# A change to a kernel

A Trainium2 kernel in Tile. Each change is traced through the code before it is run; then its result is given, and at the end why.

## The inputs

From the reference program:

~~~python
D_MODEL = 1024
BATCH = 1
SEQ = 512
DEPTH = 2
GROUP_WIDTH = D_MODEL // 4
MIX_WIDTH = 4 * GROUP_WIDTH
FOX_HEADS = 4
FOX_HEAD_DIM = GROUP_WIDTH // FOX_HEADS
Q_BLOCK = 128
GLA_HEADS = 4
GLA_DV = GROUP_WIDTH // GLA_HEADS
GLA_DK = GLA_DV // 2
GLA_GATE_RANK = 16
GLA_GATE_TAU = 16.0
GLA_CHUNK = 64
MLA_HEADS = 4
MLA_NOPE_DIM = 64
MLA_ROPE_DIM = 32
MLA_V_DIM = GROUP_WIDTH // MLA_HEADS
MLA_Q_LORA = 256
MLA_KV_LORA = 128
ROPE_THETA = 10000.0
SSM_D_INNER = GROUP_WIDTH
SSM_HEAD_DIM = 64
SSM_HEADS = SSM_D_INNER // SSM_HEAD_DIM
SSM_GROUPS = 2
SSM_STATE = 128
SSM_CONV = 4
SSM_CHUNK = 128
SSM_CONV_DIM = SSM_D_INNER + 2 * SSM_GROUPS * SSM_STATE
FFN_HIDDEN = -(-8 * D_MODEL // (3 * 256)) * 256
EPS = 1e-6
IN_COLS = sum(IN_SPLITS)
kernel_name = "hybrid_fox_gla_mla_ssd_block"
~~~

The reference program's inputs, by name, type and shape:

~~~text
x: float32 [1, 512, 1024]
positions: int32 [1, 512]
norm1: float32 [2, 1024]
w_in: float32 [2, 1024, 3000]
fox_f_bias: float32 [2, 4]
gla_gate_w2: float32 [2, 16, 128]
gla_gate_b: float32 [2, 128]
gla_out_norm: float32 [2, 64]
mla_q_norm: float32 [2, 256]
mla_w_uq: float32 [2, 256, 384]
mla_kv_norm: float32 [2, 128]
mla_w_ukv: float32 [2, 128, 512]
ssm_conv_w: float32 [2, 4, 768]
ssm_conv_b: float32 [2, 768]
ssm_dt_bias: float32 [2, 4]
ssm_A_log: float32 [2, 4]
ssm_D: float32 [2, 4]
ssm_norm: float32 [2, 256]
w_out: float32 [2, 1024, 1024]
norm2: float32 [2, 1024]
w_gate: float32 [2, 1024, 2816]
w_up: float32 [2, 1024, 2816]
w_down: float32 [2, 2816, 1024]
final_norm: float32 [1024]
~~~

## The kernel

This version passes the check below. Parts that the changes do not touch are left out, as marked.

~~~python
import numpy as np
import concourse.bass as bass
import concourse.tile as tile
from concourse import mybir
AF = mybir.ActivationFunctionType
ALU = mybir.AluOpType
F32 = mybir.dt.float32
F32R = mybir.dt.float32r
I32 = mybir.dt.int32
PSUM = bass.MemoryType.PSUM
P = 128
T = 512
NB = T // P
D = 1024
KC = D // P
HID = 2816
HC = HID // P
EPS = 1e-6
FQ, FK, FV, FF = 0, 256, 512, 768
GQ, GK, GV, GR, GG = 772, 900, 1028, 1284, 1540
MCQ, MCKV, MKR = 1556, 1812, 1940
SZ, SXBC, SDT = 1972, 2228, 2996
NEG = -1.0e30
TAU = 16.0
AHEAD = 2
RAWS, PARTS = 2, 3
LOOKAHEAD = 2
RATE_F, RATE_M, RATE_S, RATE_G = 2, 2, 1, 2
WARM = 7
FIRST = """T0 T1 N0 A0 T2 N1 P00 B0 T3 N2 P01 Y0 P02 N3 T4 P03 A1 Y1 T5 P10 B1 N4 P11 P12 X2 P13 N5 Q0 T6 P04 P14 Q1 Q2
X3 N6 P05 P15 T7 Q3 Q4 W2 X4 N7 P06 P16 Q5 X5 Q6 P07 P17 Q7 X6 X7 W3 R0"""
ORDERED = lambda nc: {mybir.EngineType.PE, mybir.EngineType.DVE, mybir.EngineType.Activation}
FRONT_COLS = (GR, GR + 128, SZ, SZ + 128) + tuple(SXBC + 128 * j for j in range(6))
RINGS = dict(a=8, b=8, c=8, l=8, rg=2, m=2, gv=2, fv=2, as_=2, at=2, g=4, f=6)
ACT_SET = "natural_log_exp_and_others"
HID_PARTS = ((0, 8), (8, 15), (15, 22))
def _rope_inv():
    return np.float32(10000.0) ** (-(np.arange(16, dtype=np.float32) / np.float32(16.0)))
def _consts():
    c = np.zeros((P, 2), np.float32)
    d = np.arange(P) % 32
    c[:, 0] = _rope_inv()[d % 16]
    c[:, 1] = np.where(d < 16, -1.0, 1.0)
    return c
def _pieces():
    full = 6.283185307179586476925286766559
    rest, out = full, []
    for bits in (8, 8, 8, 24):
        m, e = np.frexp(rest)
        q = np.floor(m * 2.0 ** bits) / 2.0 ** bits * 2.0 ** e
        out.append(float(np.float32(q)))
        rest = rest - out[-1]
    return out
def trunk(tc, I, out, depth=2, dbg=None):
    nc = tc.nc
    PE, V, S, G = nc.tensor, nc.vector, nc.scalar, nc.gpsimd
    def blk(i, n=P):
        return slice(i * n, (i + 1) * n)
    from contextlib import ExitStack
    with ExitStack() as es:
        pool = lambda name, bufs=1, **k: es.enter_context(tc.tile_pool(name=name, bufs=bufs, **k))
        cp = pool("const")
        xp = pool("resid")
        ap = pool("act", bufs=8)
        wp = pool("weights", bufs=3)
        sp = pool("small", bufs=1)
        mp = pool("mix", bufs=1)
        pj = pool("psum_proj", bufs=2, space=PSUM)
        pm = pool("psum_mix", bufs=4, space=PSUM)
        pa = pool("psum_acc", bufs=2, space=PSUM)
        def ps_proj(name):
            return pj.tile([P, T], F32, tag="pj", name=name)
        def ps_mix(name):
            return pm.tile([P, T], F32, tag="pm", name=name)
        def ps_acc(name):
            return pa.tile([P, T], F32, tag="pa", name=name)
        def tmp(tag, name, cols=T, dt=F32, parts=P):
            return mp.tile([parts, cols], dt, tag=tag, bufs=RINGS[tag], name=name)
        xb = []
        def load_x(n):
            for k in range(len(xb), n):
                t = tmp("a", f"x_{k}")
                nc.sync.dma_start(t.rearrange("p (b c) -> p b c", b=NB),
                                  I["x"][0].rearrange("(b p) c -> p b c", p=P)[:, :, blk(k)])
                xb.append(t)
# ... lines 86 to 88 left out
        pcn = cp.tile([P, 16], F32, name="pcn")
        pcv = cp.tile([P, 98], F32, name="pcv")
        col = lambda i: pcn[:, i:i + 1] if i < 16 else pcv[:, i - 16:i - 15]
        ones = cp.tile([P, P], F32, name="ones")
        V.memset(ones, 1.0)
        onec = ones[:, 0:1]
        ident = cp.tile([P, P], F32, name="ident")
        G.affine_select(ident, ones, pattern=[[-1, P]], compare_op=ALU.is_equal, fill=0.0, base=0,
                        channel_multiplier=1)
# ... lines 98 to 103 left out
        tri = cp.tile([P, P], F32, name="tri")
        G.affine_select(tri, ones, pattern=[[1, P]], compare_op=ALU.is_ge, fill=0.0, base=0,
                        channel_multiplier=-1)
        zeros = tmp("f", "zeros", P)
        V.memset(zeros, 0.0)
        maskT = cp.tile([P, P], F32, name="maskT")
        G.affine_select(maskT, zeros, pattern=[[1, P]], compare_op=ALU.is_ge, fill=NEG, base=0,
                        channel_multiplier=-1)
        maskA = cp.tile([P, T], F32, name="maskA")
# ... lines 113 to 115 left out
        ones_h = cp.tile([P, P], F32, name="ones_h")
# ... lines 117 to 119 left out
        gmask = cp.tile([P, 64], I32, name="gmask")
        sel = cp.tile([40, 4, P], F32R, name="sel")
        def selectors():
            for half in range(2):
                V.tensor_copy(gmask[blk(half, 64)], tri[blk(half, 64), blk(half, 64)])
            for h in range(4):
                V.tensor_tensor(sel[:, h, :], ident[0:40, 4 + h:5 + h].broadcast_to((40, P)),
                                ident[0:40, 36 + h:37 + h].broadcast_to((40, P)), op=ALU.add)
        def load_vectors():
            prow = tmp("f", "prow", P)
            for r0, src in ((0, I["norm2"].rearrange("l (k p) -> (l k) p", p=P)),
                            (16, I["ssm_conv_w"].rearrange("l t (k p) -> (l t k) p", p=P)),
                            (64, I["ssm_conv_b"].rearrange("l (k p) -> (l k) p", p=P)),
# ... lines 133 to 138 left out
                nc.scalar.dma_start(prow[r0:r0 + n, :], src)
            for half in range(2):
                nc.scalar.dma_start(prow[96:98, blk(half, 64)], I["gla_out_norm"])
            ps = ps_mix("ppv")
            PE.transpose(ps[:, 0:98], prow[0:98], ident[0:98, 0:98])
            V.tensor_copy(pcv, ps[:, 0:98])
        bc = cp.tile([P, 2, 16], F32, name="bc")
        for i, nm in enumerate(("fox_f_bias", "ssm_dt_bias", "ssm_A_log", "ssm_D")):
            nc.gpsimd.dma_start(bc[:, :, 4 * i:4 * i + 4], I[nm].unsqueeze(0).broadcast_to((P, 2, 4)))
        rc = cp.tile([P, 2], F32, name="rc")
        dcol = cp.tile([P, 2, 2], F32, name="dcol")
        gsgn = cp.tile([P, 8], F32, name="gsgn")
        gbias = cp.tile([P, 2, 8], F32, name="gbias")
        gfac = cp.tile([P, 2, 8], F32, name="gfac")
        def gate_constants():
            V.memset(gsgn[:, 0:4], -1.0)
            V.memset(gsgn[:, 4:8], 1.0)
            V.tensor_tensor(gbias, bc[:, :, 0:8], gsgn.unsqueeze(1).broadcast_to((P, 2, 8)), op=ALU.mult)
            V.memset(gfac, -1.0)
            S.activation(gfac[:, :, 4:8], bc[:, :, 8:12], AF.Exp)
            V.tensor_scalar(gfac[:, :, 4:8], gfac[:, :, 4:8], -1.0, None, op0=ALU.mult)
            for c in range(2):
                for hh in range(2):
                    V.tensor_copy(dcol[blk(hh, 64), :, c:c + 1],
                                  bc[blk(hh, 64), :, 12 + 2 * c + hh:13 + 2 * c + hh])
        cs = cp.tile([P, T], F32, name="cs")
        def rope_tables():
            ang, kk, ab = tmp("g", "ang"), tmp("g", "kk"), tmp("g", "ab")
            posi = tmp("g", "posi", T, I32)
            nc.gpsimd.dma_start(posi, I["positions"].broadcast_to((P, T)))
            nc.gpsimd.dma_start(rc, I["rope_const"])
            V.tensor_copy(ang, posi)
            V.tensor_scalar(ang, ang, rc[:, 0:1], None, op0=ALU.mult)
            V.tensor_scalar(kk, ang, float(1.0 / (2.0 * np.pi)), 12582912.0, op0=ALU.mult, op1=ALU.add)
            V.tensor_scalar(kk, kk, -12582912.0, None, op0=ALU.add)
            for c in _pieces():
                V.scalar_tensor_tensor(ang, kk, -c, ang, op0=ALU.mult, op1=ALU.add)
            pi = float(np.nextafter(np.float32(np.pi), np.float32(0)))
            V.tensor_scalar(ang, ang, pi, -pi, op0=ALU.min, op1=ALU.max)
            V.scalar_tensor_tensor(ab, ang, -1.0, ang, op0=ALU.mult, op1=ALU.max)
            V.tensor_scalar(ab, ab, -1.0, float(np.pi / 2), op0=ALU.mult, op1=ALU.add)
            S.activation(cs[64:96], ab[64:96], AF.Sin)
            last = S.activation(cs[96:128], ang[96:128], AF.Sin)
            V.tensor_scalar(cs[96:128], cs[96:128], rc[96:128, 1:2], None, op0=ALU.mult)
            V.memset(cs[0:64], 1.0)
            return last
        class Weights:
            def __init__(self):
                self.queue, self.loaded, self.ready, self.n = [], [], [], 0
            def add(self, load, nk, ncol, pack=None):
                self.queue.append((load, nk, ncol, pack))
            def load(self):
                load, nk, ncol, pack = self.queue.pop(0)
                i, n = self.n, nk * ncol
                self.n += 1
                raw = wp.tile([P, 1024], F32, tag="wr", bufs=RAWS, name=f"wr{i}")
                load(raw[:, :n].rearrange("p (k c) -> p k c", k=nk), raw)
                self.loaded.append((raw, i, nk, ncol, pack))
            def split(self, pieces=1):
                if not self.loaded:
                    self.load()
                raw, i, nk, ncol, pack = self.loaded.pop(0)
                n = nk * ncol
                h, lo = (wp.tile([P, 1024], F32R, tag=f"w{c}", bufs=PARTS, name=f"w{c}{i}") for c in "hl")
                if pack is None:
                    for c in (blk(j, n // pieces) for j in range(pieces)):
                        S.copy(h[:, c], raw[:, c])
                        V.tensor_tensor(lo[:, c], raw[:, c], h.bitcast(F32)[:, c], op=ALU.subtract)
                        yield h, lo
                else:
                    for dst, src in pack:
                        S.copy(dst(h), src(raw))
                        V.tensor_tensor(dst(lo), src(raw), dst(h.bitcast(F32)), op=ALU.subtract)
                    nk, ncol = pack_shape[nk, ncol]
                    n = nk * ncol
                self.ready.append(tuple(t[:, :n].rearrange("p (k c) -> p k c", k=nk) for t in (h, lo)))
            def prefetch(self, n):
                while (self.queue or self.loaded) and len(self.ready) < n:
                    for _ in self.split():
                        pass
            def get(self):
                self.prefetch(AHEAD + 1)
                return self.ready.pop(0)
        W = Weights()
        pack_shape = {(2, 384): (2, 512), (1, 512): (1, 512)}
        def add_block(*srcs):
            nk = sum(s.shape[0] for s in srcs) // P
            def load(v, raw):
                k = 0
                for s in srcs:
                    n = s.shape[0] // P
                    nc.sync.dma_start(v[:, k:k + n, :], s.rearrange("(k p) c -> p k c", p=P))
                    k += n
            W.add(load, nk, srcs[0].shape[1])
        def add_small(l):
            def load(v, raw):
                G.memset(raw, 0.0)
                w = I["w_in"][l].rearrange("(k p) c -> p k c", p=P)
                for dst, src, n in ((0, FF, 4), (4, SDT, 4), (32, GG, 16), (64, MKR, 32), (96, MKR + 16, 16),
                                    (112, MKR, 16)):
                    nc.sync.dma_start(v[:, :, dst:dst + n], w[:, :, src:src + n])
            W.add(load, KC, P)
        def add_mla(l):
            v8 = lambda t, n: t[:, :8 * n].rearrange("p (k c) -> p k c", k=8)
            cut = lambda a, n, w: (lambda t: v8(t, w)[:, :, a:a + n])
            W.add(lambda v, raw: nc.sync.dma_start(v, I["mla_w_uq"][l].rearrange("(k p) c -> p k c", p=P)), 2, 384,
                  [(cut(d0, n, 128), cut(s0, n, 96)) for d0, s0, n in ((0, 0, 96), (96, 80, 16), (112, 64, 16))])
            dst = lambda i: (lambda t: t[:, blk(i, 256)].rearrange("p (h c) -> p h c", h=4))
            src = lambda i: (lambda t: t[:, :512].rearrange("p (h c) -> p h c", h=4)[:, :, blk(i, 64)])
            W.add(lambda v, raw: nc.sync.dma_start(raw[:, :512], I["mla_w_ukv"][l]), 1, 512,
                  [(dst(i), src(i)) for i in range(2)])
        def layer_weights(l):
            win, wout = I["w_in"][l], I["w_out"][l]
            cols = lambda c0: add_block(win[:, c0:c0 + P])
            for c0 in FRONT_COLS[:2]:
                cols(c0)
            add_small(l)
            for c0 in FRONT_COLS[2:] + (FK, FQ):
                cols(c0)
            tok = lambda c0: (add_block(win[0:512, c0:c0 + 256]), add_block(win[512:1024, c0:c0 + 256]))
            tok(FV)
            for c0 in (FK + P, FQ + P, MCKV, MCQ, MCQ + P, GQ, GK):
                cols(c0)
            tok(GV)
            add_mla(l)
            for i in range(4):
                add_block(wout[768:1024, blk(i, 256)], wout[0:256, blk(i, 256)])
            for r0 in (256, 512):
                for i in range(2):
                    add_block(wout[r0:r0 + 256, blk(i, 512)])
            for j0, j1 in HID_PARTS:
                for j in range(j0, j1):
                    add_block(I["w_gate"][l][:, blk(j)])
                    add_block(I["w_up"][l][:, blk(j)])
                for m in range(KC):
                    add_block(I["w_down"][l, j0 * P:j1 * P, blk(m)])
        for l in range(depth):
            layer_weights(l)
        def prod(ps, w, act, c0=0, ks=None, t=slice(0, T)):
            wh, wl = w
            n = len(act) if ks is None else KC
            for k in range(n) if ks is None else ks:
                ah, al = (a[:, t] for a in act[k])
                PE.matmul(ps, lhsT=wh[:, k, c0:c0 + P], rhs=ah, start=k == 0, stop=False)
                PE.matmul(ps, lhsT=wl[:, k, c0:c0 + P], rhs=ah, start=False, stop=False)
                last = PE.matmul(ps, lhsT=wh[:, k, c0:c0 + P], rhs=al, start=False, stop=k == n - 1)
            return last
        def prod_tok(ps, parts, b):
            n = len(parts)
            for k, ((ah, al), wh, wl) in enumerate(parts):
                PE.matmul(ps, lhsT=ah[:, blk(b)], rhs=wh, start=k == 0, stop=False)
                PE.matmul(ps, lhsT=ah[:, blk(b)], rhs=wl, start=False, stop=False)
                PE.matmul(ps, lhsT=al[:, blk(b)], rhs=wh, start=False, stop=k == n - 1)
        def rsqrt(ps, n, tag, name, r=None):
            v, t = tmp(tag, f"{name}v"), tmp(tag, f"{name}t")
            r = tmp(tag, f"{name}r") if r is None else r
            V.tensor_scalar(v, ps, 1.0 / n, EPS, op0=ALU.mult, op1=ALU.add)
            S.activation(t, v, AF.Ln)
            S.activation(r, t, AF.Exp, scale=-0.5)
            S.activation(t, r, AF.Square)
            V.scalar_tensor_tensor(v, t, -0.5, v, op0=ALU.mult, op1=ALU.mult)
            V.scalar_tensor_tensor(r, v, 1.5, r, op0=ALU.add, op1=ALU.mult)
            return r
        def rsqrt_col(src, name, n=NB):
            v, t = (sp.tile([P, n], F32, tag=f"rc{i}", name=f"{name}{i}") for i in "vt")
            r = sp.tile([P, n], F32, tag="rcr", bufs=2, name=f"{name}c")
            V.tensor_scalar(v, src, 1.0 / D, EPS, op0=ALU.mult, op1=ALU.add)
            S.activation(t, v, AF.Ln)
            S.activation(r, t, AF.Exp, scale=-0.5)
            V.tensor_tensor(t, r, r, op=ALU.mult)
            V.scalar_tensor_tensor(v, t, -0.5, v, op0=ALU.mult, op1=ALU.mult)
            V.scalar_tensor_tensor(r, v, 1.5, r, op0=ALU.add, op1=ALU.mult)
            return r
        class Norm:
            def __init__(self, g0, name):
                self.g0, self.name, self.act = g0, name, []
            def chunk(self, k, src=None):
                name, g = self.name, col(self.g0 + k)
                src = xT[k] if src is None else src
                ah = ap.tile([P, T], F32R, tag="ah", name=f"{name}h{k}")
                al = ap.tile([P, T], F32R, tag="al", name=f"{name}l{k}")
                high = S.activation(ah, src, AF.Copy, scale=g)
                V.scalar_tensor_tensor(al, src, g, ah.bitcast(F32), op0=ALU.mult, op1=ALU.subtract)
                self.act.append((ah, al))
                return high
            def square(self, k):
                if k == 0:
                    self.acc = tmp("g", f"{self.name}acc")
                    S.activation(self.acc, xT[k], AF.Square)
                else:
                    sq = tmp("f", f"{self.name}q{k}")
                    S.activation(sq, xT[k], AF.Square)
                    (V if k == KC - 1 else G).tensor_tensor(self.acc, self.acc, sq, op=ALU.add)
            def columns(self):
                self.ps = ps_mix(f"{self.name}ms")
                for b in range(NB):
                    PE.matmul(self.ps[:, b:b + 1], lhsT=self.acc[:, blk(b)], rhs=onec, start=True, stop=True)
                self.col = rsqrt_col(self.ps[:, 0:4], self.name)
            def spread(self):
                dg = tmp("f", f"{self.name}dg")
                V.tensor_tensor(dg.rearrange("p (b t) -> p b t", b=NB), ident.unsqueeze(1).broadcast_to((P, NB, P)),
                                self.col.unsqueeze(2).broadcast_to((P, NB, P)), op=ALU.mult)
                ps = ps_mix(f"{self.name}sp")
                PE.matmul(ps, lhsT=ones, rhs=dg, start=True, stop=True)
                r = sp.tile([P, T], F32, tag="rn", name=f"{self.name}r")
                S.copy(r, ps)
                return r
            def first_two(self, pa_, pb_, split=KC - 1):
                wa, wb = W.get(), W.get()
                for ks in (range(split), range(split, KC)):
                    for ps, w in ((pa_, wa), (pb_, wb)):
                        last = prod(ps, w, self.act, ks=ks)
                with tc.issue_after(last.ins):
                    self.columns()
                return self.spread()
        def mix_tile(name):
            return tmp("m", f"{name}mix")
        def mix_operand(src, name):
            h = ap.tile([P, T], F32R, tag="ah", name=f"{name}mh")
            lo = ap.tile([P, T], F32R, tag="al", name=f"{name}ml")
            S.copy(h, src)
            V.tensor_tensor(lo, src, h.bitcast(F32), op=ALU.subtract)
            return h, lo
        def joint_gates(l, sm, res):
            ps = ps_mix(f"jg{l}")
            for b in range(NB):
                PE.transpose(ps[:, 8 * b:8 * b + 8], sm[0:8, blk(b)], ident[0:8, 0:8])
            j = lambda nm: sp.tile([P, 4, 8], F32, tag=f"j{nm}", name=f"j{nm}{l}")
            f2 = lambda t: t.rearrange("p b c -> p (b c)")
            bcast = lambda t: t.unsqueeze(1).broadcast_to((P, 4, 8))
            y, e, s, s2, p, spl, a, csum, tot = (j(n) for n in ("y", "e", "s", "q", "p", "sp", "a", "cs", "tot"))
            V.tensor_tensor(y, ps[:, 0:32].rearrange("p (b c) -> p b c", b=4), bcast(gsgn), op=ALU.mult)
            V.tensor_tensor(y, y, bcast(gbias[:, l, :]), op=ALU.add)
            V.scalar_tensor_tensor(e, y, -1.0, y, op0=ALU.mult, op1=ALU.max)
            S.activation(e, e, AF.Exp, scale=-1.0)
            V.tensor_scalar(s, e, 2.0, None, op0=ALU.add)
            V.reciprocal(s, s)
            V.tensor_tensor(s, e, s, op=ALU.mult)
            V.tensor_tensor(s2, s, s, op=ALU.mult)
            V.tensor_scalar(p, s2, 2.0 / 17, None, op0=ALU.mult)
            for k in range(7, 0, -1):
                V.scalar_tensor_tensor(p, p, 2.0 / (2 * k + 1), s2, op0=ALU.add, op1=ALU.mult)
# ... lines 381 to 383 left out
            yield
            pc_ = ps_mix(f"jc{l}")
            PE.matmul(pc_[:, 0:32], lhsT=tri, rhs=f2(a), start=True, stop=True)
            PE.matmul(pc_[:, 32:64], lhsT=ones, rhs=f2(a), start=True, stop=True)
            V.tensor_copy(f2(csum), pc_[:, 0:32])
            V.tensor_copy(f2(tot), pc_[:, 32:64])
            pre = sp.tile([P, 3, 4], F32, tag="jpre", name=f"jpre{l}")
# ... lines 391 to 394 left out
            yield
            pr = ps_mix(f"jr{l}")
            for b in range(NB):
                PE.transpose(pr[0:8, blk(b)], csum[:, b, :], ident)
            rows = sm[0:8]
            S.copy(rows, pr[0:8, :])
            rr = sp.tile([40, T], F32R, tag="jrr", name=f"jrr{l}")
# ... lines 402 to 404 left out
            ncs = sp.tile([P, 4, 4], F32, tag="jn", name=f"jn{l}")
            V.tensor_scalar(ncs, csum[:, :, 4:8], -1.0, None, op0=ALU.mult)
            dec = sp.tile([P, 4, 4], F32, tag="jd", name=f"jd{l}")
            V.tensor_tensor(dec, ncs, tot[:, :, 4:8], op=ALU.add)
            res.update(rr=rr, spl=spl, ncs=ncs, dec=dec, tot=tot)
        def ssm(l, fr, g_, res):
# ... lines 411 to 414 left out
            etot = sp.tile([P, 4, 4], F32, tag="jet", name=f"jet{l}")
# ... lines 416 to 487 left out
        def gla_gate(l, sm, res):
            w2 = sp.tile([48, P], F32, tag="w2", name=f"w2{l}")
            nc.gpsimd.dma_start(w2[32:48], I["gla_gate_w2"][l])
            pg = ps_mix(f"gg{l}")
            PE.matmul(pg, lhsT=w2[32:48], rhs=sm[32:48, :], start=True, stop=True)
            b2 = col(92 + l)
            mn, e = tmp("g", f"gmn{l}"), tmp("g", f"ge{l}")
            V.tensor_scalar(mn, pg, b2, 0.0, op0=ALU.add, op1=ALU.min)
            S.activation(e, pg, AF.Abs, bias=b2)
            S.activation(e, e, AF.Exp, scale=-1.0)
            S.activation(e, e, AF.Ln, bias=onec)
            G.tensor_tensor(mn, mn, e, op=ALU.subtract)
            yield
            restart = tmp("g", f"gre{l}")
            G.memset(restart, 1.0)
            G.memset(restart.rearrange("p (c t) -> p c t", c=8)[:, :, 0:1], 0.0)
            Gc = tmp("c", f"gG{l}")
            V.tensor_tensor_scan(Gc, restart, mn, 0.0, op0=ALU.mult, op1=ALU.add)
            res.append(Gc)
        def gla(l, q, k, v, rg, Gc, res):
# ... lines 508 to 516 left out
            eg = sp.tile([P, 8], F32, tag="geg", name=f"geg{l}")
# ... lines 518 to 534 left out
            def roles(h):
                qs, ks = (tmp("a", f"{nm}{l}_{h}", parts=96) for nm in ("gqs", "gks"))
                a = 32 * h
                first = lambda t, a: c8(t[a:a + 32])[:, :, 0:32]
                second = lambda t, a: c8(t[a:a + 32])[:, :, 32:64]
                for t, src, ed, half in ((qs, q, eqd, second), (ks, k, ekd, first)):
                    G.memset(t, 0.0)
                    V.tensor_tensor(half(t, 0), half(src, a), half(e32, a), op=ALU.mult)
                    V.tensor_tensor(first(t, 32), first(src, a), first(ed, a), op=ALU.mult)
                    V.tensor_tensor(second(t, 64), second(src, a), second(ed, a), op=ALU.mult)
                return qs, ks
            st = [None]
            for c in range(7):
# ... lines 548 to 552 left out
                s = mp.tile([P, 64], F32, tag=f"gst{c}", name=f"gst{l}_{c}")
# ... lines 554 to 594 left out
        def attention(l, nm, terms, v, res):
            def front(h, qb):
                n, u = (qb + 1) * P, f"{nm}{l}_{h}_{qb}"
                ps = ps_mix(f"s{u}")
                for i, (q, k, d) in enumerate(terms[h]):
                    PE.matmul(ps[:, :n], lhsT=q[:d, blk(qb)], rhs=k[:d, :n], start=i == 0, stop=i == len(terms[h]) - 1)
                s = tmp("as_", f"as{u}")
                mx = sp.tile([P, 2], F32, tag="amx", bufs=8, name=f"mx{u}")
                V.tensor_tensor_reduce(s[:, :n], ps[:, :n], maskA[:, T - n:], 1.0, 3.0e38, ALU.add, ALU.min,
                                       accum_out=mx[:, 0:1])
                S.activation(s[:, :n], s[:, :n], AF.Exp, scale=-1.0, bias=mx[:, 0:1], accum_out=mx[:, 1:2])
                V.reciprocal(mx[:, 1:2], mx[:, 1:2])
                V.tensor_scalar(s[:, :n], s[:, :n], mx[:, 1:2], None, op0=ALU.mult)
                return s
            def back(h, qb, s, o):
                n, u = (qb + 1) * P, f"{nm}{l}_{h}_{qb}"
                pt = ps_mix(f"pt{u}")
                for kb in range(qb + 1):
                    PE.transpose(pt[:, blk(kb)], s[:, blk(kb)], ident)
                t = tmp("at", f"at{u}")
                S.copy(t[:, :n], pt[:, :n])
                for kb in range(qb + 1):
                    PE.matmul(o[blk(h % 2, 64), blk(qb)], lhsT=v[kb // 2][:, blk(4 * (kb % 2) + h, 64)],
                              rhs=t[:, blk(kb)], start=kb == 0, stop=kb == qb)
            blocks = [(h, qb) for h in range(4) for qb in range(NB)]
            o, held = None, []
            for i in range(len(blocks) + LOOKAHEAD):
                if i < len(blocks):
                    while len(terms) <= blocks[i][0]:
                        yield
                    held.append(front(*blocks[i]))
                if i >= LOOKAHEAD:
                    h, qb = blocks[i - LOOKAHEAD]
                    if (h % 2, qb) == (0, 0):
                        o = ps_acc(f"{nm}o{l}_{h // 2}")
                    back(h, qb, held.pop(0), o)
                    if (h % 2, qb) == (1, NB - 1):
                        res.append(mix_operand(o, f"{nm}{l}_{h // 2}"))
                yield
        def latents(l, nm, chunks, g0, res):
            sqs = []
            for i, c in enumerate(chunks):
                sq = tmp("f", f"msq{nm}{l}_{i}")
                S.activation(sq, c, AF.Square)
                sqs.append(sq)
            if len(sqs) == 2:
                G.tensor_tensor(sqs[0], sqs[0], sqs[1], op=ALU.add)
            yield
            ps = ps_mix(f"mn{nm}{l}")
            PE.matmul(ps, lhsT=ones, rhs=sqs[0], start=True, stop=True)
            rn = rsqrt(ps, P * len(chunks), "f", f"mr{nm}{l}")
            yield
            for i, c in enumerate(chunks):
                V.scalar_tensor_tensor(c, c, col(g0 + i), rn, op0=ALU.mult, op1=ALU.mult)
                h = tmp("l", f"m{nm}h{l}_{i}", dt=F32R)
                lo = tmp("l", f"m{nm}l{l}_{i}", dt=F32R)
                S.copy(h, c)
                V.tensor_tensor(lo, c, h.bitcast(F32), op=ALU.subtract)
                res.append((h, lo))
        def last_part(us):
            acc, xg, banks = tmp("g", "nfacc"), [], {}
            def feature(m, ps, t):
                V.tensor_tensor(xT[m][:, t], xT[m][:, t], ps[:, t], op=ALU.add)
                V.tensor_scalar(xg[m][:, t], xT[m][:, t], col(104 + m), None, op0=ALU.mult)
                sq = tmp("f", f"nfq{m}") if m else acc
                S.activation(sq[:, t], xT[m][:, t], AF.Square)
                if m:
                    (G if m < KC - 2 else V).tensor_tensor(acc[:, t], acc[:, t], sq[:, t], op=ALU.add)
            def turn(b, m, bank=None):
                if (b, m // 4) not in banks:
                    banks[b, m // 4] = bank(f"fo{b}_{m // 4}")
                PE.transpose(banks[b, m // 4][:, blk(m % 4)], xg[m][:, blk(b)], ident)
            pair = []
            for m in range(KC):
                xg.append(ap.tile([P, T], F32, tag="ah", name=f"xg{m}"))
                ps, w = ps_proj(f"dl_{m}"), W.get()
                if m >= KC - 2:
                    pair.append((m, ps, w))
                    continue
                prod(ps, w, us)
                feature(m, ps, slice(0, T))
                for b in range(2):
                    turn(b, m, ps_acc if m >= 4 else ps_mix)
            for half in range(2):
                t, bs = blk(half, 256), range(2 * half, 2 * half + 2)
                for m, ps, w in pair:
                    prod(ps[:, t], w, us, t=t)
                    feature(m, ps, t)
                for m in range(KC) if half else (6, 7):
                    for b in bs:
                        turn(b, m, ps_proj if m >= 4 else ps_mix)
                ps = ps_mix(f"fms{half}")
                for b in bs:
                    PE.matmul(ps[:, b % 2:b % 2 + 1], lhsT=acc[:, blk(b)], rhs=onec, start=True, stop=True)
                rc = rsqrt_col(ps[:, 0:2], f"nf{half}", 2)
                for h in range(2):
                    for b in bs:
                        o = tmp("c", f"foo{b}_{h}")
                        if b % 2:
                            V.tensor_scalar(o, banks[b, h], rc[:, b % 2:b % 2 + 1], None, op0=ALU.mult)
                        else:
                            S.activation(o, banks[b, h], AF.Copy, scale=rc[:, b % 2:b % 2 + 1])
                        nc.sync.dma_start(out[0, blk(b), blk(h, T)], o)
        class Runner:
            def __init__(self):
                self.act = []
            def start(self, gen, rate=1):
                self.act.append((gen, rate))
            def step(self):
                for item in list(self.act):
                    for _ in range(item[1]):
                        if next(item[0], self) is self:
                            self.act.remove(item)
                            break
            def drain(self, *gens):
                while any(g in [a[0] for a in self.act] for g in gens):
                    self.step()
        R = Runner()
        xT = [xp.tile([P, T], F32, name=f"xT{k}") for k in range(KC)]
        W.load()
        load_x(4)
        W.load()
        load_x(KC)
        norm = Norm(0, "n1_0")
        ps2 = [ps_mix(f"ft0_{j}") for j in range(2)]
        acc = tmp("g", "ssq")
        w2, xps, halves = [], [], []
        def first(op):
            k = int(op[-1])
            if op[0] == "T":
                xps.append((ps_acc if k % 2 else ps_proj)(f"xt_{k}"))
                for b in range(NB):
                    PE.transpose(xps[k][:, blk(b)], xb[k][:, blk(b)], ident)
# ... lines 728 to 733 left out
            elif op[0] == "A":
                halves.append(W.split(2))
                w2.append([t.rearrange("p (k c) -> p k c", k=KC) for t in next(halves[k])])
            elif op[0] == "B":
                list(halves[k])
                W.ready.pop()
            elif op[0] == "W":
                list(W.split())
            elif op[0] == "P":
                j = int(op[1])
                prod(ps2[j], w2[j], norm.act, ks=[k])
            elif op[0] == "R":
                ssq = cp.tile([P, NB], F32, name="ssq")
                V.tensor_reduce(ssq, acc.rearrange("p (b c) -> p b c", b=NB), axis=mybir.AxisListType.X, op=ALU.add)
                norm.col = rsqrt_col(ssq, "n1_0")
            elif op[0] == "Q":
                sq = tmp("f", f"xq{k}") if k else acc
                S.activation(sq, xb[k], AF.Square)
                if k:
                    return G.tensor_tensor(acc, acc, sq, op=ALU.add)
        with tc.manual_schedule(engines=ORDERED(nc)):
            squares = None
            for op in FIRST.split():
                squares = first(op) or squares
            r = norm.spread()
        selectors()
        load_vectors()
        gate_constants()
        for l in range(depth):
            act = norm.act
            if l:
                ps2 = [ps_mix(f"ft{l}_{j}") for j in range(2)]
                r = norm.first_two(*ps2)
            rcol = norm.col
            ps = ps_proj(f"sm{l}")
            prod(ps, W.get(), act)
            sm = sp.tile([P, T], F32, tag="sm", name=f"sm{l}")
            V.tensor_tensor(sm, ps, r, op=ALU.mult)
            gates = {}
            R.start(joint_gates(l, sm, gates))
            rg, fr = [], []
            for j in range(10):
                if j < 2:
                    ps = ps2[j]
                else:
                    ps = ps_proj(f"ft{l}_{j}")
                    prod(ps, W.get(), act)
                a = tmp("f", f"fa{l}_{j}")
                if j < 4:
                    V.tensor_tensor(a, ps, r, op=ALU.mult)
                else:
                    c = tmp("f", f"cv{l}_{j}")
                    V.tensor_tensor(c, ps, r, op=ALU.mult)
                    wc = lambda t: col(32 + l * 24 + t * 6 + j - 4)
                    S.activation(a, c, AF.Identity, scale=wc(3), bias=col(80 + l * 6 + j - 4))
                    for n in (1, 2, 3):
                        conv = V.scalar_tensor_tensor(a[:, n:], c[:, :T - n], wc(3 - n), a[:, n:], op0=ALU.mult, op1=ALU.add)
                o = tmp("rg" if j < 2 else "a", f"fo{l}_{j}")
                silu = S.activation(o, a, AF.Silu)
                (rg if j < 2 else fr).append(o)
                R.step()
            if l == 0:
                with tc.issue_after(silu.ins), tc.issue_after(conv.ins), tc.issue_after(squares.ins):
                    silu = rope_tables()
            with tc.issue_after(silu.ins):
                S.preload_act_table_set(ACT_SET)
            mix_a = {"s": [], "g": []}
            Gl = []
            def behind(gen):
                for i in range(99):
                    with tc.issue_after(silu.ins):
                        if next(gen, gen) is gen:
                            return
                    yield
            g_s = behind(ssm(l, fr, gates, mix_a["s"]))
            R.start(g_s, RATE_S)
            R.step()
            def plain(tag, name, scale=1.0):
                ps = ps_proj(f"{name}{l}")
                prod(ps, W.get(), act)
                t = tmp(tag, f"{name}t{l}")
                V.scalar_tensor_tensor(t, ps, scale, r, op0=ALU.mult, op1=ALU.mult)
                R.step()
                return t
            def tokens(tag):
                v = [tmp(tag, f"{tag}{l}_{i}") for i in range(2)]
                ws = [W.get(), W.get()]
                parts = [(act[k], ws[k // 4][0][:, k % 4, :], ws[k // 4][1][:, k % 4, :]) for k in range(KC)]
                for b in range(NB):
                    ps = ps_proj(f"{tag}p{l}_{b}")[:, 0:256]
                    prod_tok(ps, parts, b)
                    S.activation(v[b // 2][:, blk(b % 2, 256)], ps, AF.Copy, scale=rcol[:, b:b + 1])
                    if b % 2:
                        R.step()
                return v
            rr = gates["rr"]
            f_terms = []
            mix_f, mix_m = [], []
            for c in range(2):
                hold = {}
                for nm, scale, one, row in (("k", 1.0, -1.0, 66), ("q", -0.125, 1.0, 64)):
                    ps = ps_proj(f"f{nm}p{l}_{c}")
                    prod(ps, W.get(), act)
                    for hh in range(2):
                        h, sl = 2 * c + hh, blk(hh, 64)
                        t = tmp("f", f"f{nm}t{l}_{h}", parts=64)
                        a, b = (tmp("cb"[c], f"f{nm}{i}{l}_{h}", dt=F32R, parts=n) for i, n in (("a", P), ("b", 68)))
                        V.scalar_tensor_tensor(t, ps[sl], scale, r[sl], op0=ALU.mult, op1=ALU.mult)
                        S.copy(a[0:64], t)
                        lo, again = (b[0:64], a[64:128]) if nm == "k" else (a[64:128], b[0:64])
                        V.tensor_tensor(lo, t, a.bitcast(F32)[0:64], op=ALU.subtract)
                        S.copy(again, t)
                        G.memset(b.bitcast(F32)[64:68], one)
                        nc.gpsimd.dma_start(b[row:row + 2], rr[h:h + 33:32])
                        hold[nm, hh] = a, b
                    R.step()
                for hh in range(2):
                    f_terms.append([(hold["q", hh][i], hold["k", hh][i], n) for i, n in ((0, P), (1, 68))])
                if c == 0:
                    fv = tokens("fv")
                    g_f = attention(l, "f", f_terms, fv, mix_f)
                    R.start(g_f, RATE_F)
            lat = {"k": [], "q": []}
            ckv = plain("f", "mckv")
            g_lat = [latents(l, "k", [ckv], 98 + l, lat["k"])]
            R.start(g_lat[0])
            cq = [plain("f", f"mcq{c}") for c in range(2)]
            g_lat.append(latents(l, "q", cq, 94 + 2 * l, lat["q"]))
            R.start(g_lat[1])
            R.start(gla_gate(l, sm, Gl))
            gq = plain("a", "gq", 32.0 ** -0.5)
            gk = plain("a", "gk")
            gv = tokens("gv")
            g_g = gla(l, gq, gk, gv, rg, Gl[0], mix_a["g"])
            R.start(g_g, RATE_G)
            R.drain(*g_lat)
            wq = W.get()
            mqh = []
            for hd in range(4):
                ps = ps_proj(f"uq{l}_{hd}")
                prod(ps, wq, lat["q"], c0=hd * P)
                t = tmp("b", f"mqh{l}_{hd}")
                V.scalar_tensor_tensor(t, ps, -(96.0 ** -0.5), cs, op0=ALU.mult, op1=ALU.mult)
                mqh.append(t)
                if hd % 2:
# ... lines 879 to 881 left out
            for c in range(2):
                ps = ps_proj(f"uk{l}_{c}")
                prod(ps, wk, lat["k"], c0=c * P)
                S.copy(mkh[2 * c][0:64], ps[0:64])
                last = V.tensor_copy(mkh[2 * c + 1][0:64], ps[64:128])
            R.step()
            x, x2 = tmp("f", f"mrx{l}"), tmp("f", f"mrx2{l}")
            V.tensor_tensor(x[64:128], sm[64:128], cs[64:128], op=ALU.mult)
            S.copy(x2[64:96], x[96:128])
            with tc.issue_after(last.ins):
                V.tensor_tensor(mkh[0][64:96], x[64:96], x2[64:96], op=ALU.add)
            V.tensor_copy(mkh[0][96:128], mkh[0][64:96])
# ... lines 894 to 905 left out
            R.drain(g_s, g_f)
            norm2 = Norm(16 + l * 8, f"n2_{l}")
            ops = [mix_operand(t, f"ms{l}_{i}") for i, t in enumerate(mix_a["s"])] + mix_f
            for i in range(4):
                w = W.get()
                for c in range(2):
                    m = 2 * i + c
                    ps = ps_proj(f"oa{l}_{m}")
                    prod(ps, w, ops, c0=c * P)
                    V.tensor_tensor(xT[m], xT[m], ps, op=ALU.add)
                    R.step()
            R.drain(g_g)
            mix_g = [mix_operand(t, f"mg{l}_{i}") for i, t in enumerate(mix_a["g"])]
            for nm, ops in (("g", mix_g), ("m", mix_m)):
                if nm == "m":
                    R.drain(g_m)
                for i in range(2):
                    w = W.get()
                    for c in range(4):
                        m = 4 * i + c
                        ps = (ps_mix if nm == "m" else ps_proj)(f"o{nm}{l}_{m}")
                        prod(ps, w, ops, c0=c * P)
                        V.tensor_tensor(xT[m], xT[m], ps, op=ALU.add)
                        R.step()
                        if nm == "m":
                            norm2.chunk(m)
                            norm2.square(m)
            act = norm2.act
            last_layer = l == depth - 1
            norm = None if last_layer else Norm((l + 1) * 8, f"n1_{l + 1}")
            r = None
            for j0, j1 in HID_PARTS:
                us = []
                for j in range(j0, j1):
                    pg, pu = ps_proj(f"g{l}_{j}"), ps_mix(f"u{l}_{j}")
                    if r is None:
                        r = norm2.first_two(pg, pu)
                    else:
                        prod(pg, W.get(), act)
                    t, s = tmp("f", f"ft{l}_{j}"), tmp("f", f"fs{l}_{j}")
                    V.tensor_tensor(t, pg, r, op=ALU.mult)
                    silu = S.activation(s, t, AF.Silu)
                    G.tensor_tensor(s, s, r, op=ALU.mult)
                    if j:
                        prod(pu, W.get(), act)
                    V.tensor_tensor(t, pu, s, op=ALU.mult)
                    uh, ul = tmp("a", f"uh{l}_{j}", dt=F32R), tmp("b", f"ul{l}_{j}", dt=F32R)
                    S.copy(uh, t)
                    V.tensor_tensor(ul, t, uh.bitcast(F32), op=ALU.subtract)
                    us.append((uh, ul))
                if j1 == HC:
                    with tc.issue_after(silu.ins):
                        S.preload_act_table_set(ACT_SET)
                if j1 == HC and last_layer:
                    last_part(us)
                    continue
                for m in range(KC):
                    ps = ps_proj(f"d{l}_{j0}_{m}")
                    prod(ps, W.get(), us)
                    V.tensor_tensor(xT[m], xT[m], ps, op=ALU.add)
                    if j1 == HC:
                        norm.chunk(m)
                        norm.square(m)
_INS = ["x", "positions", "norm1", "w_in", "fox_f_bias", "gla_gate_w2", "gla_gate_b", "gla_out_norm",
        "mla_q_norm", "mla_w_uq", "mla_kv_norm", "mla_w_ukv", "ssm_conv_w", "ssm_conv_b", "ssm_dt_bias",
        "ssm_A_log", "ssm_D", "ssm_norm", "w_out", "norm2", "w_gate", "w_up", "w_down", "final_norm"]
def kernel(**inputs):
    import concourse.bacc as bacc
    from concourse.bass_utils import run_bass_kernel_spmd
    nc = bacc.Bacc("TRN2", target_bir_lowering=False, num_devices=1)
    arrays = {f"in_{n}_dram": np.ascontiguousarray(inputs[n]) for n in _INS}
    arrays["in_rope_const_dram"] = _consts()
    I = {}
    for n in _INS + ["rope_const"]:
        a = arrays[f"in_{n}_dram"]
        I[n] = nc.dram_tensor(f"in_{n}_dram", a.shape, mybir.dt.from_np(a.dtype), kind="ExternalInput").ap()
    out = nc.dram_tensor("out_0_dram", (1, T, D), F32, kind="ExternalOutput").ap()
    with tile.TileContext(nc) as tc:
        trunk(tc, I, out)
    r = run_bass_kernel_spmd(nc, [arrays], core_ids=[0])
    return r.results[0]["out_0_dram"]
~~~

## The check

Each version is built for the chip and then run in the instruction-level simulator with its race detector on. The run must end, and the outputs must be finite and agree with the reference within bounds. A version can fail by a data race, a semaphore race, a deadlock, NaN or inf, wrong values, a read of memory that it has not written, or a refusal by the build. The simulator fills memory that was never written with NaN and refuses most reads of bytes that still belong to an earlier tile. Tile gives a tile its slot at its first write; tiles of one tag take their slots in the order in which the code first writes them, while other ready work may be reordered; a deadlock over slots is found when the kernel is built.

## Change 1, to the kernel above

~~~diff
--- before.py
+++ after.py
@@ -27,6 +27,8 @@
 LOOKAHEAD = 2
 RATE_F, RATE_M, RATE_S, RATE_G = 2, 2, 1, 2
 WARM = 7
+RJ = 3
+TAIL = 4
 FIRST = """T0 T1 N0 A0 T2 N1 P00 B0 T3 N2 P01 Y0 P02 N3 T4 P03 A1 Y1 T5 P10 B1 N4 P11 P12 X2 P13 N5 Q0 T6 P04 P14 Q1 Q2
 X3 N6 P05 P15 T7 Q3 Q4 W2 X4 N7 P06 P16 Q5 X5 Q6 P07 P17 Q7 X6 X7 W3 R0"""
 ORDERED = lambda nc: {mybir.EngineType.PE, mybir.EngineType.DVE, mybir.EngineType.Activation}
@@ -162,7 +164,7 @@
                     V.tensor_copy(dcol[blk(hh, 64), :, c:c + 1],
                                   bc[blk(hh, 64), :, 12 + 2 * c + hh:13 + 2 * c + hh])
         cs = cp.tile([P, T], F32, name="cs")
-        def rope_tables():
+        def rope_angles():
             ang, kk, ab = tmp("g", "ang"), tmp("g", "kk"), tmp("g", "ab")
             posi = tmp("g", "posi", T, I32)
             nc.gpsimd.dma_start(posi, I["positions"].broadcast_to((P, T)))
@@ -177,10 +179,12 @@
             V.tensor_scalar(ang, ang, pi, -pi, op0=ALU.min, op1=ALU.max)
             V.scalar_tensor_tensor(ab, ang, -1.0, ang, op0=ALU.mult, op1=ALU.max)
             V.tensor_scalar(ab, ab, -1.0, float(np.pi / 2), op0=ALU.mult, op1=ALU.add)
+            V.memset(cs[0:64], 1.0)
+            return ang, ab
+        def rope_tables(ang, ab):
             S.activation(cs[64:96], ab[64:96], AF.Sin)
             last = S.activation(cs[96:128], ang[96:128], AF.Sin)
             V.tensor_scalar(cs[96:128], cs[96:128], rc[96:128, 1:2], None, op0=ALU.mult)
-            V.memset(cs[0:64], 1.0)
             return last
         class Weights:
             def __init__(self):
@@ -274,9 +278,9 @@
                     add_block(I["w_down"][l, j0 * P:j1 * P, blk(m)])
         for l in range(depth):
             layer_weights(l)
-        def prod(ps, w, act, c0=0, ks=None, t=slice(0, T)):
+        def prod(ps, w, act, c0=0, ks=None, t=slice(0, T), nk=None):
             wh, wl = w
-            n = len(act) if ks is None else KC
+            n = len(act) if ks is None else nk or KC
             for k in range(n) if ks is None else ks:
                 ah, al = (a[:, t] for a in act[k])
                 PE.matmul(ps, lhsT=wh[:, k, c0:c0 + P], rhs=ah, start=k == 0, stop=False)
@@ -343,14 +347,18 @@
                 r = sp.tile([P, T], F32, tag="rn", name=f"{self.name}r")
                 S.copy(r, ps)
                 return r
-            def first_two(self, pa_, pb_, split=KC - 1):
+            def first_two(self, pa_, pb_, split=KC - 1, with_col=True):
                 wa, wb = W.get(), W.get()
                 for ks in (range(split), range(split, KC)):
                     for ps, w in ((pa_, wa), (pb_, wb)):
                         last = prod(ps, w, self.act, ks=ks)
                 with tc.issue_after(last.ins):
-                    self.columns()
-                return self.spread()
+                    if with_col:
+                        self.columns()
+                        return self.spread()
+                    ps = ps_mix(f"{self.name}ms")
+                    PE.matmul(ps, lhsT=ones, rhs=self.acc, start=True, stop=True)
+                    return rsqrt(ps, D, "f", self.name, sp.tile([P, T], F32, tag="rn", name=f"{self.name}r"))
         def mix_tile(name):
             return tmp("m", f"{name}mix")
         def mix_operand(src, name):
@@ -675,11 +683,15 @@
                 feature(m, ps, slice(0, T))
                 for b in range(2):
                     turn(b, m, ps_acc if m >= 4 else ps_mix)
-            for half in range(2):
-                t, bs = blk(half, 256), range(2 * half, 2 * half + 2)
-                for m, ps, w in pair:
-                    prod(ps[:, t], w, us, t=t)
+            def part(i, half, ks):
+                m, ps, w = pair[i]
+                t = blk(half, 256)
+                last = prod(ps[:, t], w, us, ks=ks, t=t, nk=len(us))
+                if ks[-1] == len(us) - 1:
                     feature(m, ps, t)
+                return last
+            def finish(half):
+                bs = range(2 * half, 2 * half + 2)
                 for m in range(KC) if half else (6, 7):
                     for b in bs:
                         turn(b, m, ps_proj if m >= 4 else ps_mix)
@@ -695,6 +707,15 @@
                         else:
                             S.activation(o, banks[b, h], AF.Copy, scale=rc[:, b % 2:b % 2 + 1])
                         nc.sync.dma_start(out[0, blk(b), blk(h, T)], o)
+            n = len(us)
+            part(0, 0, range(n))
+            part(1, 0, range(n))
+            last = part(0, 1, range(TAIL))
+            with tc.issue_after(last.ins):
+                finish(0)
+            part(0, 1, range(TAIL, n))
+            part(1, 1, range(n))
+            finish(1)
         class Runner:
             def __init__(self):
                 self.act = []
@@ -780,21 +801,24 @@
                     prod(ps, W.get(), act)
                 a = tmp("f", f"fa{l}_{j}")
                 if j < 4:
-                    V.tensor_tensor(a, ps, r, op=ALU.mult)
+                    front = V.tensor_tensor(a, ps, r, op=ALU.mult)
+                    if l == 0 and j == RJ:
+                        with tc.issue_after(front.ins), tc.issue_after(squares.ins):
+                            angles = rope_angles()
                 else:
                     c = tmp("f", f"cv{l}_{j}")
                     V.tensor_tensor(c, ps, r, op=ALU.mult)
                     wc = lambda t: col(32 + l * 24 + t * 6 + j - 4)
                     S.activation(a, c, AF.Identity, scale=wc(3), bias=col(80 + l * 6 + j - 4))
                     for n in (1, 2, 3):
-                        conv = V.scalar_tensor_tensor(a[:, n:], c[:, :T - n], wc(3 - n), a[:, n:], op0=ALU.mult, op1=ALU.add)
+                        V.scalar_tensor_tensor(a[:, n:], c[:, :T - n], wc(3 - n), a[:, n:], op0=ALU.mult, op1=ALU.add)
                 o = tmp("rg" if j < 2 else "a", f"fo{l}_{j}")
                 silu = S.activation(o, a, AF.Silu)
                 (rg if j < 2 else fr).append(o)
                 R.step()
-            if l == 0:
-                with tc.issue_after(silu.ins), tc.issue_after(conv.ins), tc.issue_after(squares.ins):
-                    silu = rope_tables()
+            with tc.issue_after(silu.ins):
+                if l == 0:
+                    silu = rope_tables(*angles)
             with tc.issue_after(silu.ins):
                 S.preload_act_table_set(ACT_SET)
             mix_a = {"s": [], "g": []}
@@ -854,13 +878,13 @@
                     g_f = attention(l, "f", f_terms, fv, mix_f)
                     R.start(g_f, RATE_F)
             lat = {"k": [], "q": []}
+            R.start(gla_gate(l, sm, Gl))
             ckv = plain("f", "mckv")
             g_lat = [latents(l, "k", [ckv], 98 + l, lat["k"])]
             R.start(g_lat[0])
             cq = [plain("f", f"mcq{c}") for c in range(2)]
             g_lat.append(latents(l, "q", cq, 94 + 2 * l, lat["q"]))
             R.start(g_lat[1])
-            R.start(gla_gate(l, sm, Gl))
             gq = plain("a", "gq", 32.0 ** -0.5)
             gk = plain("a", "gk")
             gv = tokens("gv")
@@ -939,7 +963,7 @@
                 for j in range(j0, j1):
                     pg, pu = ps_proj(f"g{l}_{j}"), ps_mix(f"u{l}_{j}")
                     if r is None:
-                        r = norm2.first_two(pg, pu)
+                        r = norm2.first_two(pg, pu, with_col=False)
                     else:
                         prod(pg, W.get(), act)
                     t, s = tmp("f", f"ft{l}_{j}"), tmp("f", f"fs{l}_{j}")
~~~

### Trace

1. The hunks, in order.
 - Constants `RJ = 3` and `TAIL = 4`.
 - `rope_tables` is split. `rope_angles` takes the four `g` tiles, the two DMAs, the DVE chain and the memset of `cs[0:64]`. `rope_tables(ang, ab)` keeps the Sins and the sign multiply.
 - `prod` gains `nk`.
 - `first_two` gains `with_col`. Its false branch uses one `pm` bank, two `f` tiles and the `rn` tile.
 - `last_part` is cut into `part` and `finish`; the second half of m=6 is cut at k=4, with `finish(0)` between.
 - `rope_angles` is called at j=3 of layer 0, `rope_tables` after the loop, and `conv` goes.
 - `gla_gate` starts before `plain("f", "mckv")`, touching tags `w2`, `g`, `c`, `pm`.
 - The FFN calls `first_two(..., with_col=False)`.

2. Names. `front` is assigned in `trunk`, while `attention` defines its own local `front`, so its calls do not change meaning. `conv` had its only printed reader in the removed `issue_after`. `angles` is set at l=0, j=3 and read only under `if l == 0`. At l=1 the `with` body creates no instruction, so it has nothing to attach an edge to.

3. Rope bytes. `ang` and `ab` are full [128,512] tiles, written by the DVE chain before `S.activation(cs[64:96], ab[64:96], AF.Sin)`. `rc` is loaded inside `rope_angles` and read again for `cs[96:128]`. `cs[0:64]` comes from the memset, rows 64 to 95 from cosine, 96 to 127 from sine: every row has a writer before the `mqh` multiplies read it.

4. Can the `g` ring (4) stall with `ang` and `ab` held across j=4 to 9? First writes are ssq, then posi, ang, kk, ab. The fifth can take ssq's slot, freed once `V.tensor_reduce(ssq, acc...)` has run. That reduce lies before `r = norm.spread()`, and the first rope DVE operation is after `front`, which reads `r`. While `ang` and `ab` are held, posi and kk free up. The holders end at the Sins, which wait for the j=9 silu; that needs projections, `r`, `f` and `a` slots, and no later `g` tile. The omitted lines of `joint_gates` and `ssm` may use tags that cannot be counted. No cycle shows.

5. The edges: `issue_after` acts on its instruction's own engine. `front` orders DVE work, `squares` the Pool-queue DMAs. Neither precedes itself. The old edge from `conv` only delayed the DVE; the data dependence of `cs[96:128]` on the second Sin remains and Tile supplies its semaphore.

6. `with_col=False`. The matmul `lhsT=ones, rhs=self.acc` has K=128, M=128, N=512 fp32: one full bank. Every output row holds the sum over partitions of `acc`, hence over 1024 features. `rsqrt(ps, D, ...)` divides by 1024 and adds EPS, then refines by one Newton step, the same formula as `rsqrt_col`. Each of the 128 rows has the same token vector, which is what the broadcast `r` was.

7. Does anyone still need `norm2.col`? `rcol = norm.col` uses the n1 norm: layer 0 sets it at op R, layer 1 through the default `first_two`. `norm2.col` has no printed reader. Tile `rn` has one slot; the earlier `r` is last read in the projections and latents phase, traced before the new S write. The two `f` tiles v and t end inside `rsqrt`, and `f` has six slots. `pm` holds `pu` and ms, where formerly `pu`, ms and sp. The step closes.

8. `gla_gate` earlier: does Gc in `c` collide with the eight fox tiles made by `"cb"[0]`? The ring is 8, so Gc is ninth and needs a head-0 tile released. `g_f` starts at c=0's end. The two R.steps of c=1 advance it by four iterations: fronts (0,0) to (0,3). The mckv step runs `g_f` for i=4,5 and then the gate's first part; the cq0 step runs i=6,7 and then the gate's second part, since `g_f` precedes it in the list. All readers of the eight `c` tiles are therefore traced before Gc's scan. The ring wait points only backwards.

9. Is `Gl[0]` present when `gla(..., Gl[0], ...)` is built? Gc is appended at the gate's second step, in cq0; gla comes after gq, gk and gv. `mn`, `e`, `restart` occupy three `g` slots and follow the rope tiles, whose last readers do not depend on the gate. `sm[32:48]` is already written, and `joint_gates` overwrites only rows 0 to 7. Latents take `f`, which the gate does not, so their order in the `f` ring is unchanged. The ssm tiles are left out; no statement about them is possible.

10. `part` arithmetic. `HID_PARTS[-1]` is (15,22), so n=7. `range(7)`: start at k=0, stop at k=6, via `nk=7`. The tail's `range(4)` starts at 0 and never stops; `ks[-1]` is 3, so no feature. `range(4,7)` continues without start, stops at 6, then calls feature. `first_two` passes no `nk` and keeps 8. The weights from `w_down` are [128,7,128], and k reaches 6.

11. Could the open group in `ps6[:,256:512]` be cleared? The Trainium skill's PSUM page says `first_mm` clears bits over the whole 2 KiB bank on the written quadrants. Between k=3 and k=4, PE starts are the transposes into `banks[b,1]` (tag `pa`) and the `fms0` columns (tag `pm`). m=7's second half comes later, in the other `pj` bank. Tag `pj` gets fo2_1 and fo3_1 only in `finish(1)`, after both features. No start hits ps6's bank. Its own k=0 start clears bits over columns 0:256, but those are complete and only the bits go, not data.

12. DVE reads `ps6[:,0:256]` in feature(6, half 0) while PE wants columns 256 onward of the same bank. The Trainium skill names that a collision by bank and quadrant; Tile's same-bank tracking within one tensor orders the two engines. The matmul `last` thus follows that read. The read needs only `part(0,0)`, so no loop.

13. `finish(0)` reads: transposes of `xg[6]` and `xg[7]` columns 0:256, written by both half-0 features; `acc` blocks 0 and 1, complete for all eight m. Later `acc[:,256:512]` writes are disjoint. Its PE work is placed after `last`, which needs nothing from `finish(0)`. In `finish(1)`, fo2_0 takes the fourth `pm` slot and fo3_0 that of fms0, released by the read in `rsqrt_col`, which precedes it.

14. Weighing: no certain fault appears. The riskiest new access is the accumulation held open across `finish(0)`, closed by `ps_proj if m >= 4 else ps_mix` allocating nothing in `pj` until the second finish; next is Gc's slot, closed by `g_f` standing ahead in the Runner list. Residual doubt is in the omitted `ssm` and `joint_gates` ring use. The forecast is that the version passes.

Verdict before the run: it passes the check (chance of passing: 88 in 100).

### Result

The version passed the check.

## Why change 1 passed

A near version deadlocked:

~~~text
DeadlockException: Deadlock detected!
Tile jrr1_5505 (needed by I-5506, InstMemset from kernel.py::406) is waiting for a slot of tag 'jrr' of pool 'small' (bufs=1); all of that tag's slots are held by jrr0_517.
Tile gG0_988 (needed by I-989, InstTensorScalarPtr from kernel.py::509) is waiting for a slot of tag 'c' of pool 'mix' (bufs=8); all of that tag's slots are held by fka0_0_880, fka0_1_889, fkb0_0_881, fkb0_1_890, fqa0_0_950, fqa0_1_959, fqb0_0_951, fqb0_1_960.
Tile sw0_0_1069 (needed by I-1070, InstTensorTensor from kernel.py::468) is waiting for a slot of tag 'g' of pool 'mix' (bufs=4); all of that tag's slots are held by ce0_0_1066, gmn0_911, gre0_985, scs0_0_1062.
[cut]
~~~

From that version to this one:

~~~diff
--- before.py
+++ after.py
@@ -348,5 +348,5 @@
                 S.copy(r, ps)
                 return r
-            def first_two(self, pa_, pb_, split=KC - 1):
+            def first_two(self, pa_, pb_, split=KC - 1, with_col=True):
                 wa, wb = W.get(), W.get()
                 for ks in (range(split), range(split, KC)):
@@ -354,6 +354,10 @@
                         last = prod(ps, w, self.act, ks=ks)
                 with tc.issue_after(last.ins):
-                    self.columns()
-                return self.spread()
+                    if with_col:
+                        self.columns()
+                        return self.spread()
+                    ps = ps_mix(f"{self.name}ms")
+                    PE.matmul(ps, lhsT=ones, rhs=self.acc, start=True, stop=True)
+                    return rsqrt(ps, D, "f", self.name, sp.tile([P, T], F32, tag="rn", name=f"{self.name}r"))
         def mix_tile(name):
             return tmp("m", f"{name}mix")
@@ -848,5 +852,4 @@
                 return v
             rr = gates["rr"]
-            R.start(gla_gate(l, sm, Gl))
             f_terms = []
             mix_f, mix_m = [], []
@@ -876,4 +879,5 @@
                     R.start(g_f, RATE_F)
             lat = {"k": [], "q": []}
+            R.start(gla_gate(l, sm, Gl))
             ckv = plain("f", "mckv")
             g_lat = [latents(l, "k", [ckv], 98 + l, lat["k"])]
@@ -960,5 +964,5 @@
                     pg, pu = ps_proj(f"g{l}_{j}"), ps_mix(f"u{l}_{j}")
                     if r is None:
-                        r = norm2.first_two(pg, pu)
+                        r = norm2.first_two(pg, pu, with_col=False)
                     else:
                         prod(pg, W.get(), act)
~~~

The risky place is tag `c`, which has eight slots. At c=0, a and b tiles for k and q in two heads take all eight; `Gc`, which `gla_gate` writes in its second part, is the ninth. Its slot exists only once one of those eight is released, and the first to be released are those of head 0, after its four fronts have read them.

In the near version `R.start(gla_gate(l, sm, Gl))` stands before the loop. The gate's parts run at the k and q steps of c=0, so the scan into `Gc` precedes the creation of `g_f`. The message shows it: `gG0_988` waits on `fka0_0_880` to `fqb0_1_960`. Meanwhile `gmn0_911` and `gre0_985`, which the scan reads, keep two of the four `g` slots, and `sw0_0_1069` waits behind them. How this stops attention is likely the tiles that stalled work holds; the message is cut there. `jrr1_5505` is likely a consequence.

Here the start follows `R.start(g_f, RATE_F)`. Two steps of c=1 trace i=0 to 3, mckv traces i=4,5, cq0 traces i=6,7, and `g_f` precedes the gate in the list. All eight readers are traced before `Gc`. The rule is first writes in code order within a tag, from the stated check. The `first_two` edit, in the same diff, has no part in the printed lines of the message.

The trace in hindsight. Step 8 decided it: eight `c` tiles, `Gc` ninth, and the `g_f` iterations i=0 to 7 recount exactly, with the gate's second part after i=6,7. Step 9's three `g` tiles for the gate recount as well, as do seven chunks in step 10 and the bank argument of step 11. Step 14 ranked the open accumulation above the slot of `Gc`, though the near run failed at the latter. Steps 4 and 9 left the `ssm` and `joint_gates` ring use open, since those lines are left out; the near message shows further `g` tiles, `ce0_0_1066`, `scs0_0_1062` and `sw0_0_1069`, beside the gate's. The pass settles that no slot deadlock arises here; the chip was not run.

To carry over. When a generator's start is moved in a kernel with shared tag rings, count the runner steps until its first write to a full ring, and check that the readers which free its slot are traced before it or do not wait, through data or slots, for it or for work behind it.
